# Rework of the kernel's tail: order of the last normalisation, the final residual adds, and the PE work around the last output-row transposes

A Trainium2 kernel in raw Bass, reviewed for correctness before it was run.

## The reference

~~~python
import jax, jax.numpy as jnp
from jax import lax
import numpy as np
D_MODEL = 1024
BATCH = 1
SEQ = 1024
DEPTH = 2
DEC_BATCH = 1
DEC_SEQ = 32
PAST_LEN = 256
CHUNK = 64
A_CHUNK = 128
D_A = D_MODEL // 2
A_HEADS = 4
A_HEAD_DIM = D_A // A_HEADS
D_B = D_MODEL // 2
B_HEADS = 8
B_HEAD_DIM = D_B // B_HEADS
B_CONV = 4
LRU_C = 8.0
D_C = D_MODEL
C_CONV = 3
D_FF = 4 * D_MODEL
N_EVEN = (DEPTH + 1) // 2
N_ODD = DEPTH // 2
D_IN_EVEN = 2 * D_A + 2 * D_B
EPS = 1e-6
kernel_name = "hybrid_gmlp_rglru_shortconv_stream_step"
def rmsnorm(x, g):
    xf = x.astype(jnp.float32)
    y = xf * lax.rsqrt(jnp.mean(xf * xf, axis=-1, keepdims=True) + EPS)
    return (y * g.astype(jnp.float32)).astype(x.dtype)
def causal_dwconv(x, buf, w):
    width = w.shape[0]
    T = x.shape[1]
    xf = jnp.concatenate([buf.astype(x.dtype), x], axis=1)
    y = w[0] * xf[:, 0:T]
    for k in range(1, width):
        y = y + w[k] * xf[:, k:k + T]
    return y, xf[:, -(width - 1):]
def spatial_gating(u, v, w_s, b_s):
    bsz, T, _ = v.shape
    L = min(T, A_CHUNK)
    n = T // L
    pos = jnp.arange(L)
    mask = (pos[None, :] // CHUNK) <= (pos[:, None] // CHUNK)
    w = jnp.where(mask[None], w_s[:, :L, :L], 0).astype(v.dtype)
    vc = v.reshape(bsz, n, L, A_HEADS, A_HEAD_DIM)
    s = jnp.einsum('hij,bnjhc->bnihc', w, vc) + b_s[:, :L].T[None, None, :, :, None].astype(v.dtype)
    return u * s.reshape(bsz, T, D_A)
def rg_lru(x, h0, wa, ba, wx, bx, lam):
    bsz, T, _ = x.shape
    xh = x.reshape(bsz, T, B_HEADS, B_HEAD_DIM)
    r = jax.nn.sigmoid((jnp.einsum('bthi,hij->bthj', xh, wa).reshape(bsz, T, D_B) + ba).astype(jnp.float32))
    ig = jax.nn.sigmoid((jnp.einsum('bthi,hij->bthj', xh, wx).reshape(bsz, T, D_B) + bx).astype(jnp.float32))
    log_a = -LRU_C * r * jax.nn.softplus(-lam.astype(jnp.float32))
    a = jnp.exp(log_a)
    bterm = jnp.sqrt(-jnp.expm1(2.0 * log_a)) * ig * x.astype(jnp.float32)
    def combine(p, q):
        a1, b1 = p
        a2, b2 = q
        return a1 * a2, a2 * b1 + b2
    a_cum, b_cum = lax.associative_scan(combine, (a, bterm), axis=1)
    h = b_cum + a_cum * h0.astype(jnp.float32)[:, None]
    return h.astype(x.dtype), h[:, -1].astype(x.dtype)
def mixer_even(h, conv_buf, h0, w_in, v_gain, w_s, b_s, conv_w, conv_b, wa, ba, wx, bx, lam, w_out):
    z = h @ w_in
    u, v, xb, gb = jnp.split(z, [D_A, 2 * D_A, 2 * D_A + D_B], axis=-1)
    u = jax.nn.gelu(u)
    v = rmsnorm(jax.nn.gelu(v), v_gain)
    a_out = spatial_gating(u, v, w_s, b_s)
    xc, new_buf = causal_dwconv(xb, conv_buf, conv_w)
    hr, h_last = rg_lru(xc + conv_b, h0, wa, ba, wx, bx, lam)
    b_out = hr * jax.nn.gelu(gb)
    out = jnp.concatenate([a_out, b_out], axis=-1) @ w_out
    return out, v, new_buf, h_last
def mixer_odd(h, conv_buf, w_in, conv_w, w_out):
    bg, cg, xv = jnp.split(h @ w_in, 3, axis=-1)
    y, new_buf = causal_dwconv(cg * xv, conv_buf, conv_w)
    return (bg * y) @ w_out, new_buf
def trunk(x, b_conv, b_h, c_conv, p):
    v_rows, b_conv_new, b_h_new, c_conv_new = [], [], [], []
    for l in range(DEPTH):
        hn = rmsnorm(x, p['norm_mix_pre'][l])
        if l % 2 == 0:
            e = l // 2
            m, v, bc, bh = mixer_even(hn, b_conv[e], b_h[e], p['w_in_even'][e], p['a_v_gain'][e],
                                      p['a_w_s'][e], p['a_b_s'][e], p['b_conv_w'][e], p['b_conv_b'][e],
                                      p['b_wa'][e], p['b_ba'][e], p['b_wx'][e], p['b_bx'][e],
                                      p['b_lambda'][e], p['w_out_even'][e])
            v_rows.append(v)
            b_conv_new.append(bc)
            b_h_new.append(bh)
        else:
            o = l // 2
            m, cc = mixer_odd(hn, c_conv[o], p['c_w_in'][o], p['c_conv_w'][o], p['c_w_out'][o])
            c_conv_new.append(cc)
        x = x + rmsnorm(m, p['norm_mix_post'][l])
        hn = rmsnorm(x, p['norm_ffn_pre'][l])
        f = jnp.square(jax.nn.relu(hn @ p['mlp_up'][l])) @ p['mlp_down'][l]
        x = x + rmsnorm(f, p['norm_ffn_post'][l])
    return x, jnp.stack(v_rows), jnp.stack(b_conv_new), jnp.stack(b_h_new), jnp.stack(c_conv_new)
def setup_inputs(seed: int = 0) -> dict:
    key = jax.random.key(seed)
    ks = jax.random.split(key, 32)
    nrm = lambda k, shape, s: jax.random.normal(k, shape, jnp.float32) * s
    gain = lambda k, shape: 1.0 + 0.05 * jax.random.normal(k, shape, jnp.float32)
    a_init = jax.random.uniform(ks[19], (N_EVEN, D_B), jnp.float32, 0.9, 0.999)
    return {
        'x_prompt': nrm(ks[0], (BATCH, SEQ, D_MODEL), 1.0),
        'x_sample': nrm(ks[1], (DEC_BATCH, DEC_SEQ, D_MODEL), 1.0),
        'cache_b_conv': nrm(ks[2], (N_EVEN, DEC_BATCH, B_CONV - 1, D_B), 1.0),
        'state_b_h': nrm(ks[3], (N_EVEN, DEC_BATCH, D_B), 0.5),
        'cache_c_conv': nrm(ks[4], (N_ODD, DEC_BATCH, C_CONV - 1, D_C), 1.0),
        'norm_mix_pre': gain(ks[5], (DEPTH, D_MODEL)),
        'norm_mix_post': gain(ks[6], (DEPTH, D_MODEL)),
        'norm_ffn_pre': gain(ks[7], (DEPTH, D_MODEL)),
        'norm_ffn_post': gain(ks[8], (DEPTH, D_MODEL)),
        'w_in_even': nrm(ks[9], (N_EVEN, D_MODEL, D_IN_EVEN), D_MODEL ** -0.5),
        'a_v_gain': gain(ks[10], (N_EVEN, D_A)),
        'a_w_s': nrm(ks[11], (N_EVEN, A_HEADS, A_CHUNK, A_CHUNK), A_CHUNK ** -0.5),
        'a_b_s': 1.0 + 0.1 * jax.random.normal(ks[12], (N_EVEN, A_HEADS, A_CHUNK), jnp.float32),
        'b_conv_w': nrm(ks[13], (N_EVEN, B_CONV, D_B), B_CONV ** -0.5),
        'b_conv_b': nrm(ks[14], (N_EVEN, D_B), 0.01),
        'b_wa': nrm(ks[15], (N_EVEN, B_HEADS, B_HEAD_DIM, B_HEAD_DIM), B_HEAD_DIM ** -0.5),
        'b_ba': nrm(ks[16], (N_EVEN, D_B), 0.1),
        'b_wx': nrm(ks[17], (N_EVEN, B_HEADS, B_HEAD_DIM, B_HEAD_DIM), B_HEAD_DIM ** -0.5),
        'b_bx': nrm(ks[18], (N_EVEN, D_B), 0.1),
        'b_lambda': jnp.log(a_init) - jnp.log1p(-a_init),
        'w_out_even': nrm(ks[20], (N_EVEN, D_A + D_B, D_MODEL), (D_A + D_B) ** -0.5),
        'c_w_in': nrm(ks[21], (N_ODD, D_MODEL, 3 * D_C), D_MODEL ** -0.5),
        'c_conv_w': nrm(ks[22], (N_ODD, C_CONV, D_C), C_CONV ** -0.5),
        'c_w_out': nrm(ks[23], (N_ODD, D_C, D_MODEL), D_C ** -0.5),
        'mlp_up': nrm(ks[24], (DEPTH, D_MODEL, D_FF), D_MODEL ** -0.5),
        'mlp_down': nrm(ks[25], (DEPTH, D_FF, D_MODEL), D_FF ** -0.5),
    }
def reference(x_prompt, x_sample, cache_b_conv, state_b_h, cache_c_conv,
              norm_mix_pre, norm_mix_post, norm_ffn_pre, norm_ffn_post,
              w_in_even, a_v_gain, a_w_s, a_b_s, b_conv_w, b_conv_b, b_wa, b_ba, b_wx, b_bx,
              b_lambda, w_out_even, c_w_in, c_conv_w, c_w_out, mlp_up, mlp_down):
    p = dict(norm_mix_pre=norm_mix_pre, norm_mix_post=norm_mix_post,
             norm_ffn_pre=norm_ffn_pre, norm_ffn_post=norm_ffn_post,
             w_in_even=w_in_even, a_v_gain=a_v_gain, a_w_s=a_w_s, a_b_s=a_b_s,
             b_conv_w=b_conv_w, b_conv_b=b_conv_b, b_wa=b_wa, b_ba=b_ba, b_wx=b_wx, b_bx=b_bx,
             b_lambda=b_lambda, w_out_even=w_out_even, c_w_in=c_w_in, c_conv_w=c_conv_w,
             c_w_out=c_w_out, mlp_up=mlp_up, mlp_down=mlp_down)
    dt = x_prompt.dtype
    zb = jnp.zeros((N_EVEN, BATCH, B_CONV - 1, D_B), dt)
    zh = jnp.zeros((N_EVEN, BATCH, D_B), dt)
    zc = jnp.zeros((N_ODD, BATCH, C_CONV - 1, D_C), dt)
    y_prompt, _, bconv_p, bh_p, cconv_p = trunk(x_prompt, zb, zh, zc, p)
    y_sample, v_s, bconv_s, bh_s, cconv_s = trunk(x_sample, cache_b_conv, state_b_h, cache_c_conv, p)
    return (y_prompt, y_sample, v_s, bconv_p, bh_p, cconv_p, bconv_s, bh_s, cconv_s)
_drawn_inputs = setup_inputs
def setup_inputs(seed=0):
    import zlib
    import numpy as np
    out = dict(_drawn_inputs(seed))
    spreads = {}
    factors = {}
    for name, (base, spread) in spreads.items():
        noise = np.random.default_rng([zlib.crc32(name.encode()), seed]).standard_normal(out[name].shape)
        drawn = base * np.exp(spread * noise) if base else spread * noise
        out[name] = __import__('jax').numpy.asarray(drawn.astype(out[name].dtype))
    for name, factor in factors.items():
        out[name] = (out[name] * factor).astype(out[name].dtype)
    return out
~~~

## The kernel before

This version passed the check below.

Parts that the change does not touch are left out, as marked.

~~~python
from collections import namedtuple
from contextlib import ExitStack
import concourse.bass as bass
from concourse import mybir
P = 128
D = 1024
SEQ = 1024
DEC = 32
TOK = SEQ + DEC
NT = 3
TT = TOK // NT
KC = D // P
FF = 4096
GROUPS = FF // D
HALF = D // 2
HC = HALF // P
EPS = 1e-6
CB = 4
CC = 3
NJ = 4
JW = TT // NJ
NB = 6
M0, M1 = 6, 7
V_GAIN, V_CONV_B, V_BIAS, V_LAMBDA, V_H0 = 0, 64, 80, 92, 96
V_CONV_C, V_VALUE, V_ROWS = 100, 124, 128
V_FIRST = 16
G_MIX_PRE, G_FFN_PRE, G_MIX_POST, G_FFN_POST = 0, 2, 4, 6
PRE_GAIN = [G_MIX_PRE, G_FFN_PRE, G_MIX_PRE + 1, G_FFN_PRE + 1]
POST_GAIN = [G_MIX_POST, G_FFN_POST, G_MIX_POST + 1, G_FFN_POST + 1]
T_CONV_B, T_H, T_CONV_C, T_COLS = 0, 24, 32, 64
LB = (CB - 1) + SEQ + (CB - 1) + DEC
LV = LB - (CB - 1)
LT = LV // 3
LS = SEQ + CB - 1
PB = (CC - 1) + SEQ + (CC - 1) + DEC
PS = SEQ + CC - 1
F32 = mybir.dt.float32
F32R = mybir.dt.float32r
ALU = mybir.AluOpType
ACT = mybir.ActivationFunctionType
Unit = namedtuple("Unit", "load t src kind m")
Load = namedtuple("Load", "name row col slot free first")
EVEN_COLS = [8, 9, 10, 11, 4, 5, 6, 7, 12, 13, 14, 15, 0, 1, 2, 3]
EVEN_KINDS = ["xb"] * 4 + ["v"] * 4 + ["gb"] * 4 + ["u"] * 4
ROTATING = ("p0", "p1", "p2")
# ... lines 46 to 127 left out
def build(nc, A, O):
    UNITS, LOADS, START, OUT = plan()
    N_UNITS, N_LOADS = len(UNITS), len(LOADS)
    BLOCK = [o + 12 for o in OUT]
# ... lines 132 to 139 left out
    SCALAR_OUT = ("eo", "oo")
# ... lines 141 to 150 left out
    with ExitStack() as ctx:
# ... lines 152 to 160 left out
        def sem(name):
            return ctx.enter_context(nc.semaphore(name))
        CH = KC * TOK
# ... lines 164 to 238 left out
        def pt(buf, c, t):
            return buf[:, c * TOK + t * TT:c * TOK + t * TT + TT]
        def part(buf, k0, k1, t, c0=0, c1=TT):
            return tiles3(buf)[:, k0:k1, t * TT + c0:t * TT + c1]
        def rstd_wide(t, n, c0=0, c1=TT):
            return rstd[:, t * TT + c0:t * TT + c1].unsqueeze(1).to_broadcast([P, n, c1 - c0])
        def vec(i, rows=P):
# ... lines 246 to 265 left out
        W = [w_views(l.slot, i) for i, l in enumerate(LOADS)]
# ... lines 267 to 271 left out
        SLOTS = ROTATING + ("s", "x", "ha", "hb")
        fill = [sum(LOADS[j].slot == l.slot for j in range(i)) for i, l in enumerate(LOADS)]
        x_save = [nc.dram_tensor(f"x_save{u}", [P, CH], F32, kind="Internal").ap() for u in range(4)]
        ps = ctx.enter_context(nc.psum_tensor("ps", [P, 8, 512], F32))
# ... lines 276 to 369 left out
        NORM = {}
# ... lines 371 to 374 left out
        COLS_STEP = {("post", 0): (4, 5), ("post", 1): (8, 6), ("pre", 0): (10, 6), ("post", 2): (13, 3),
                     ("pre", 1): (16, 2), ("pre", 2): (20, 4)}
        SPREAD_STEP = {("post", 0): (5, 3), ("post", 1): (9, 5), ("pre", 0): (13, 1), ("post", 2): (14, 4),
                       ("pre", 1): (17, 5), ("pre", 2): (21, 6)}
        COL_AT, SPREAD_AT = {}, {}
# ... lines 380 to 383 left out
        OUT_LAST = [b + 4 * t + 3 for b in BLOCK for t in range(NT)] + [b - 1 for b in BLOCK]
        FIRST_TWO = [s + i for s in START[1:] for i in range(2)]
        EARLY_LOW = [UNITS[s].load + i for s in START[1:] for i in (2, 3)]
        GATE_STEPS = (((10, 5), (11, 0), (11, 3), (11, 6), (12, 1), (12, 4)),
# ... lines 388 to 390 left out
        CONV_AT = (8, 10, 14, 21)
        DECAY_AT = (12, 17, 23, 30)
        SCAN_AT = (13, 18, 24, 31)
        SPATIAL_FIRST = 31
        SPATIAL_BANK = [M1, M1] + [M0, M1] * 5
        GATE_AT = {at: (j, i) for j, steps in enumerate(GATE_STEPS) for i, at in enumerate(steps)}
        VALUE_AT = {(16 + 3 * c + (i + 1) // 2, (5, 1, 5)[i]): (c, i) for c in range(HC) for i in range(3)}
        SPATIAL_AT = {(SPATIAL_FIRST + i, 3): i for i in range(3 * HC)}
        SMALL_AT = set(GATE_AT) | set(VALUE_AT)
        MIX = [4, 5, 6, 7, 0, 1, 2, 3]
        TMP_NO = {n: i for i, n in enumerate(n for n, u in enumerate(UNITS) if u.kind in ("k2", "k0"))}
        UNIT_OF = {(u.kind, u.m, u.t): n for n, u in enumerate(UNITS) if u.kind in ("k1", "k2", "k0")}
# ... lines 403 to 409 left out
        def _(sp):
# ... lines 411 to 424 left out
            def save(u, t):
                sp.dma_start(part(x_save[u], 0, KC, t), part(f, 0, KC, t)).then_inc(x_saved, 16)
            xp = A["x_prompt"][0].rearrange("(n p) d -> p n d", p=P)
            for n in range(SEQ // P):
# ... lines 429 to 448 left out
            for l in range(4, N_LOADS):
                for b in range(3):
                    i = entry[b + 1]
                    if l in (i + 1, i + 4, i + 5):
                        t = (i + 1, i + 4, i + 5).index(l)
                        sp.wait_ge(x_new, 6 * b + 2 * t + 2)
                        save(b + 1, t)
                load(l)
# ... lines 457 to 468 left out
                if LOADS[l].slot == "x" and LOADS[l].col == 3:
                    b = START.index(max(s for s in START if s <= LOADS[l].free))
                    sp.wait_ge(x_saved, 48 * (b + 1))
                    for t in range(NT):
                        sp.dma_start(part(x_old, 0, KC, t), part(x_save[b], 0, KC, t)).then_inc(x_back[t], 16)
            yp = O["y_prompt"][0].rearrange("n (k c) -> n k c", c=P)
            ys = O["y_sample"][0].rearrange("n (k c) -> n k c", c=P)
# ... lines 476 to 489 left out
        def _(pool):
            nc.gpsimd.memset(ident[:, :], 0.0).then_inc(consts, 1)
            pool.wait_ge(consts, 1)
            nc.gpsimd.affine_select(out=ident[:, :], in_=ident[:, :], compare_op=ALU.not_equal, fill=1.0, base=0,
                                    pattern=[[-1, P]], channel_multiplier=1).then_inc(consts, 1)
            nc.gpsimd.memset(ones[:, :], 1.0).then_inc(consts, 1)
            nc.gpsimd.memset(eps[:, :], EPS).then_inc(consts, 1)
            nc.gpsimd.memset(xb_pad[:, :, 0:CB - 1], 0.0).then_inc(zeros, 1)
# ... lines 498 to 516 left out
            for n in TMP_NO:
                u = UNITS[n]
                c, t = u.m, u.t
                if u.kind == "k2":
# ... lines 521 to 525 left out
                    if c >= 4 and t == 0:
                        pool.wait_ge(cconv, 6 * (c - 1))
                        pool.wait_ge(ctails, 2 * (c - 1))
                    pool.wait_ge(evac_d, evac_no[UNIT_OF["k1", c, t]] + 1)
                    pool.wait_ge(evac_d, evac_no[n] + 1)
                    for (o0, w, tok, smp) in tile_pieces(t):
# ... lines 532 to 545 left out
        def _(pe):
            EVEN_ORDER = (4, 5, 6, 7, 0, 1, 2, 3)
            IN_ORDER = tuple(range(KC))
            def unit(n):
                u = UNITS[n]
                X = u.src == "X"
# ... lines 552 to 607 left out
            def col_sums(b, what, t):
# ... lines 609 to 614 left out
                for j in range(NJ):
                    c0 = t * TT + j * JW
                    last = nc.tensor.matmul(ps[0:JW, M0, j:j + 1], sq_sum[:, c0:c0 + JW], ones[:, 0:1],
                                            start=True, stop=True)
                last.then_inc(col, 1)
            def spread(b, what, t):
                n = NORM[b, what, t]
                pe.wait_ge(inverted, n + 1)
                wait(pe, rs_ready, n)
                for j in range(NJ):
                    last = nc.tensor.transpose(ps[:, M1, j * JW:(j + 1) * JW],
                                               rcol[0:JW, j:j + 1].to_broadcast([JW, P]), ident[0:JW, 0:JW])
                last.then_inc(bc, 1)
            def x_block(n, a):
                pe.wait_ge(x_in[n], 16)
                for k in range(KC):
                    last = nc.tensor.transpose(ps[:, a + k // 4, (k % 4) * P:(k % 4 + 1) * P],
                                               x_rows[:, n, k * P:(k + 1) * P], ident[:, :])
                last.then_inc(x0_t, 1)
            def rows_spread(n):
                pe.wait_ge(row_inv, n + 1)
                if n == 2:
                    pe.wait_ge(row_ok, 1)
                    last = nc.tensor.transpose(ps[:, M0, 0:DEC], row_rstd[0:DEC, 8:9].to_broadcast([DEC, P]),
                                               ident[0:DEC, 0:DEC])
                else:
                    for i in range(4):
                        m = 4 * n + i
                        last = nc.tensor.transpose(ps[:, (M0, M1)[n], i * P:(i + 1) * P],
                                                   row_rstd[:, m:m + 1].to_broadcast([P, P]), ident[:, :])
                last.then_inc(row_bc, 1)
            def gate(j, n):
# ... lines 647 to 653 left out
                wait(pe, gate_act, n)
                nc.tensor.matmul(ps[:, M0, 0:LT], gate_w[:, g, j, :], xc[j % 2][:, t * LT:(t + 1) * LT],
                                 start=True, stop=True).then_inc(gate_pe, 1)
            def values_to_rows(c, part_no):
                if part_no == 0:
# ... lines 659 to 661 left out
                if part_no < 2:
                    for n in range(4):
                        m = 4 * part_no + n
                        last = nc.tensor.transpose(ps[:, M1, n * P:(n + 1) * P], gelu[c % 2][:, m * P:(m + 1) * P],
                                                   ident[:, :])
                else:
                    last = nc.tensor.transpose(ps[0:DEC, M1, 0:P], gelu[c % 2][:, SEQ:TOK], ident[:, :])
                last.then_inc(vt_pe, 1)
            def spatial(n):
                h, part_no = n // 3, n % 3
                a = SPATIAL_BANK[n]
                if n == 0:
                    pe.wait_ge(v_ok, 9)
                    pe.wait_ge(ws_masked, 1)
                if n == 2:
                    pe.wait_ge(gate_act, 24)
                wait(pe, sgu_ok, n if n < 2 else n - 1)
                if part_no < 2:
                    for i in range(4):
                        last = nc.tensor.matmul(ps[:, a, i * P:(i + 1) * P],
                                                v_tok[:, 4 * part_no + i, h * P:(h + 1) * P], ws_t[:, h, :],
                                                start=True, stop=True)
                else:
                    last = nc.tensor.matmul(ps[:, a, 0:DEC], v_tok_s[:, h * P:(h + 1) * P], ws_t[0:DEC, h, 0:DEC],
                                            start=True, stop=True)
                last.then_inc(sgu_pe, 1)
            def out_rows(i, a):
                t, c0, n, rows = out_piece(i)
                pe.wait_ge(x_new, 18 + i + 1)
                for k in range(KC):
                    c = k * TOK + t * TT + c0
                    last = nc.tensor.transpose(ps[0:n, a + k // 4, (k % 4) * P:(k % 4 + 1) * P], f[:, c:c + n],
                                               ident[:, :])
                last.then_inc(o_pe, 1)
            X_BLOCK_AT = {(0, 3): (3, M0), (0, 7): (4, 4), (1, 4): (5, M0), (2, 0): (6, 4), (2, 5): (7, M0)}
            def between(n, i):
                if n < START[1]:
                    if (n, i) in X_BLOCK_AT:
                        m, a = X_BLOCK_AT[n, i]
                        if m == 3:
                            pe.wait_ge(c_ok, 1)
                        if m == 4:
                            pe.wait_ge(x0_a, 3)
                            pe.wait_ge(x0_b, 3)
                        if m > 4:
                            pe.wait_ge(x0_a, m - 1)
                            pe.wait_ge(x0_b, m - 1)
                        x_block(m, a)
                    if (n, i) == (4, 1):
                        pe.wait_ge(x_in[8], 16)
                        pe.wait_ge(x0_a, 8)
                        for k in range(KC):
                            last = nc.tensor.transpose(ps[:, M0, k * DEC:(k + 1) * DEC], x_rows_s[:, k * P:(k + 1) * P],
                                                       ident[0:DEC, 0:DEC])
                        last.then_inc(x0_t, 1)
                    if (n, i) == (4, 3):
                        pe.wait_ge(x0_b, 8)
                        pe.wait_ge(v_in2, 16 * N_VEC2)
                        nc.tensor.transpose(ps[:, M1, 0:V_ROWS], vec_rows[:, :], ident[:, :])
                        nc.tensor.transpose(ps[:, M1, P:P + CACHE_ROWS], cache_rows[:, :],
                                            ident[0:CACHE_ROWS, 0:CACHE_ROWS]).then_inc(c_t, 1)
                    if (n, i) == (3, 7):
                        pe.wait_ge(x0_a, 7)
# ... lines 725 to 733 left out
                    if (n, i) == (9, 4):
                        pe.wait_ge(s_in, 32)
                        pe.wait_ge(row_ok, 2)
                        for h in range(HC):
                            last = nc.tensor.transpose(ps[:, M1, h * P:(h + 1) * P], ws_raw[:, h, :], ident[:, :])
                        last.then_inc(ws_pe, 1)
                    if (n, i) in GATE_AT:
# ... lines 741 to 747 left out
                if (n, i) in SPREAD_AT:
                    spread(*SPREAD_AT[n, i])
                if (n, i) == (START[3] + 30, 3):
                    pe.wait_ge(tails, 4 * HC)
                    pe.wait_ge(ctails, 2 * KC)
                    nc.tensor.transpose(ps[0:T_COLS, M0, 0:P], tail[:, :], ident[:, :]).then_inc(t_pe, 1)
                if (n, i) == (BLOCK[3] + 10, 2):
                    pe.wait_ge(rs_ready, NORM[3, "post", 1] + 1)
                    out_rows(0, M0)
                if (n, i) == (BLOCK[3] + 10, 6):
                    pe.wait_ge(o_a, 1)
                    out_rows(1, M0)
            pe.wait_ge(warm, 1)
            for i in range(2):
                nc.tensor.matmul(ps[:, 5, 0:TT], tmp[0][:, 0:P], tmp[0][:, :], start=True, stop=True)
            pe.wait_ge(consts, 4)
            x_block(0, 0)
            x_block(1, 2)
            pe.wait_ge(v_in, 16)
            nc.tensor.transpose(ps[:, M1, 0:V_FIRST], vec_rows[0:V_FIRST, :], ident[0:V_FIRST, 0:V_FIRST]
                                ).then_inc(c_t, 1)
            x_block(2, 4)
            for n in range(N_UNITS):
                unit(n)
            B = BLOCK[3]
            pe.wait_ge(evac_d, evac_no[B + 7] + 1)
            out_rows(2, 0)
            pe.wait_ge(o_a, 2)
            col_sums(3, "post", 2)
            pe.wait_ge(evac_d, evac_no[B + 9] + 1)
            out_rows(3, 2)
            spread(3, "post", 2)
            pe.wait_ge(evac_d, evac_no[B + 11] + 1)
            out_rows(4, 4)
            pe.wait_ge(rs_ready, NORM[3, "post", 2] + 1)
            out_rows(5, M0)
            for i, a in LAST_ROWS:
                pe.wait_ge(o_a, i - 3)
                out_rows(i, a)
        @block.scalar
        def _(act):
            def high(l):
                act.wait_ge(w_in[LOADS[l].slot], (32 if LOADS[l].slot in ("ha", "hb") else 16) * (fill[l] + 1))
                nc.scalar.copy(W[l][0], W[l][2]).then_inc(w_high, 1)
            def rs_root(b, what, t):
                n = NORM[b, what, t]
                act.wait_ge(col, n + 1)
                wait(act, inverted, n)
                nc.scalar.activation(root[0:JW, :], ps[0:JW, M0, 0:NJ], ACT.Sqrt, bias=eps[0:JW, 0:1],
                                     scale=1.0 / D).then_inc(rooted, 1)
            def rs_copy(b, what, t):
                act.wait_ge(bc, NORM[b, what, t] + 1)
                nc.scalar.copy(rstd[:, t * TT:(t + 1) * TT], ps[:, M1, 0:TT]).then_inc(rs_ready, 1)
            def x_squares(u, t):
                for h in range(2):
                    act.wait_ge(x_new, 6 * (u - 1) + 2 * t + h + 1)
                    nc.scalar.activation(part(x_old, 4 * h, 4 * h + 4, t), part(f, 4 * h, 4 * h + 4, t),
                                         ACT.Square).then_inc(x_sq, 1)
            def x_part(u, t, k0, k1):
                for k in range(k0, k1):
                    if u > 0:
                        act.wait_ge(x_new, 6 * (u - 1) + 2 * t + k // 4 + 1)
                    nc.scalar.activation(pt(x_hi, k, t), pt(f, k, t), ACT.Identity,
                                         scale=gain(PRE_GAIN[u], k)).then_inc(x_high, 1)
# ... lines 812 to 841 left out
            def gather(i, a):
                t, c0, w, rows = out_piece(i)
                act.wait_ge(o_pe, i + 1)
                nc.scalar.copy(rows[0:w], ps[0:w, a:a + 2, :].rearrange("p b (k n) -> p (b k) n", k=4)
                               ).then_inc(o_a, 1)
            def turn_before(n):
                for b in range(4):
                    s = n - BLOCK[b]
                    if s == 4:
                        rs_root(b, "post", 0)
                    if s == 5:
                        rs_copy(b, "post", 0)
                    if s == 8:
                        rs_root(b, "post", 1)
                    if s == 9:
                        rs_copy(b, "post", 1)
# ... lines 858 to 912 left out
            def rows_copy(n):
                act.wait_ge(row_bc, n + 1)
                c0, w, a = ((0, 512, M0), (512, 512, M1), (SEQ, DEC, M0))[n]
                nc.scalar.copy(rstd[:, c0:c0 + w], ps[:, a, 0:w]).then_inc(row_ok, 1)
            row_squares(0)
            x_half(0)
            x_half(1)
            act.wait_ge(c_t, 1)
            nc.scalar.copy(vecs[:, 0:V_FIRST], ps[:, M1, 0:V_FIRST]).then_inc(c_ok, 1)
            x_half(2)
            act.wait_ge(w_in[LOADS[0].slot], 16)
# ... lines 924 to 947 left out
            act.wait_ge(c_t, 2)
            nc.scalar.copy(vecs[:, V_FIRST:V_ROWS], ps[:, M1, V_FIRST:V_ROWS]).then_inc(c_ok, 1)
            nc.scalar.copy(caches[:, :], ps[:, M1, P:P + CACHE_ROWS]).then_inc(c_ok, 1)
            row_squares(6)
            rows_copy(0)
# ... lines 953 to 999 left out
            def value_half(c, h):
                act.wait_ge(vt_pe, 3 * c + h + 1)
                if h < 2:
                    nc.scalar.copy(v_tok[:, 4 * h:4 * h + 4, c * P:(c + 1) * P],
                                   ps[:, M1, :].rearrange("p (n j) -> p n j", n=4)).then_inc(vt_ok, 1)
                else:
                    if c == 0:
                        act.wait_ge(row_ss, 9)
                    nc.scalar.copy(v_tok_s[:, c * P:(c + 1) * P], ps[0:DEC, M1, 0:P]).then_inc(vt_ok, 1)
            def value_roots():
                act.wait_ge(vt_ok, 12)
# ... lines 1011 to 1042 left out
            MIX_AT = {30: 0, 33: 1, 35: 2, 37: 3, 43: 4, 44: 5, 46: 6}
            def even_unit(n):
                if n == 9:
                    act.wait_ge(ws_pe, 1)
                    nc.scalar.copy(ws_t[:, :, :].rearrange("p h j -> p (h j)"), ps[:, M1, :]).then_inc(ws_ok, 1)
                for at in sorted(at for at in SMALL_AT if at[0] == n):
                    if at in GATE_AT:
# ... lines 1050 to 1084 left out
            def odd_unit(n):
                u = UNITS[n]
                c = u.m
                if u.kind == "k2" and u.t == 0:
                    odd_pad(c)
                if u.kind == "k0" and u.t == 0:
                    odd_tail(c)
                if u.kind == "k0":
                    act.wait_ge(y_mul, TMP_NO[n] + 1)
                    nc.scalar.copy(pt(h_hi, c, u.t), chunk_buf(cy, c)[:, u.t * TT:(u.t + 1) * TT]).then_inc(y_high, 1)
            for n in range(N_UNITS):
                if n == OUT[0]:
                    mix_part(7, 2)
                turn_before(n)
                kind = UNITS[n].kind
                if n < OUT[0]:
                    even_unit(n)
                if kind == "up":
                    up_unit(n)
                if kind in ("k1", "k2", "k0"):
                    odd_unit(n)
                if kind in ("eo", "oo", "dn3"):
                    out_unit(n)
                turn_after(n)
                if n == START[3] + 30:
                    act.wait_ge(t_pe, 1)
                    nc.scalar.copy(tail_rows[:, :], ps[0:T_COLS, M0, 0:P]).then_inc(t_ok, 1)
                if n == BLOCK[3] + 10:
                    gather(1, M0)
                for l in range(4, N_LOADS):
                    if high_at[l - 4] == n:
                        high(l)
            gather(2, 0)
            rs_root(3, "post", 2)
            gather(3, 2)
            rs_copy(3, "post", 2)
            gather(4, 4)
            gather(5, M0)
            for i, a in LAST_ROWS:
                t, c0, w, rows = out_piece(i)
                act.wait_ge(o_pe, i + 1)
                nc.scalar.copy(rows[0:w, 4:8, :], ps[0:w, a + 1, :].rearrange("p (k n) -> p k n", k=4)
                               ).then_inc(o_a, 1)
        @block.vector
        def _(dve):
            steps = [0]
            def link(ins):
                ins.then_inc(soft_ok, 1)
                steps[0] += 1
                dve.wait_ge(soft_ok, steps[0])
            def softplus():
                dve.wait_ge(soft_act, 2)
                e, z, z2, poly = soft[:, 1, :], soft[:, 2, :], soft[:, 3, :], soft[:, 4, :]
                link(nc.vector.tensor_scalar(soft[:, 0, :], e, 2.0, None, ALU.add))
                link(nc.vector.reciprocal(soft[:, 5, :], soft[:, 0, :]))
                link(nc.vector.tensor_tensor(z, e, soft[:, 5, :], ALU.mult))
                link(nc.vector.tensor_tensor(z2, z, z, ALU.mult))
                link(nc.vector.tensor_scalar(poly, z2, 1.0 / 15, 1.0 / 13, ALU.mult, ALU.add))
                for odd in (11, 9, 7, 5, 3, 1):
                    link(nc.vector.tensor_tensor(poly, poly, z2, ALU.mult))
                    link(nc.vector.tensor_scalar(poly, poly, 1.0 / odd, None, ALU.add))
                link(nc.vector.tensor_tensor(poly, poly, z, ALU.mult))
                link(nc.vector.tensor_scalar(soft[:, 6, :], vecs[:, V_LAMBDA:V_LAMBDA + HC], -1.0, 0.0, ALU.mult,
                                             ALU.max))
                link(nc.vector.scalar_tensor_tensor(soft[:, 6, :], poly, 2.0, soft[:, 6, :], ALU.mult, ALU.add))
                link(nc.vector.tensor_scalar(soft[:, 7, :], soft[:, 6, :], 4.0, None, ALU.mult))
                link(nc.vector.tensor_scalar(soft[:, 8, :], soft[:, 6, :], -8.0, None, ALU.mult))
# ... lines 1152 to 1161 left out
            def f_scale(b, t):
                dve.wait_ge(rs_ready, NORM[b, "post", t] + 1)
                if UNITS[BLOCK[b]].kind == "dn3":
                    dve.wait_ge(f_gained, (24 if b == 1 else 48) - 12 + 4 * (t + 1))
                else:
                    dve.wait_ge(evac_a, evac_no[BLOCK[b] + 4 * t + 3] + 1)
                if b < 3:
                    for h in range(2):
                        c = part(f, 4 * h, 4 * h + 4, t)
                        nc.vector.tensor_tensor(c, c, rstd_wide(t, 4), ALU.mult).then_inc(f_scaled, 1)
                else:
                    for s in range(3):
                        f_scale_last(3 * t + s)
            def f_scale_last(i):
                t, c0, n, rows = out_piece(i)
                c = part(f, 0, KC, t, c0, c0 + n)
                nc.vector.tensor_tensor(c, c, rstd_wide(t, KC, c0, c0 + n), ALU.mult).then_inc(f_scaled, 1)
            def x_add(b, t):
                dve.wait_ge(x_back[t], 16 * (b + 1))
                if b < 3:
                    for h in range(2):
                        dve.wait_ge(f_scaled, 6 * b + 2 * t + h + 1)
                        c = part(f, 4 * h, 4 * h + 4, t)
                        nc.vector.tensor_tensor(c, c, part(x_old, 4 * h, 4 * h + 4, t), ALU.add).then_inc(x_new, 1)
                else:
                    for s in range(3):
                        x_add_last(3 * t + s)
            def x_add_last(i):
                t, c0, n, rows = out_piece(i)
                dve.wait_ge(x_back[t], 64)
                dve.wait_ge(f_scaled, 18 + i + 1)
                c = part(f, 0, KC, t, c0, c0 + n)
                nc.vector.tensor_tensor(c, c, part(x_old, 0, KC, t, c0, c0 + n), ALU.add).then_inc(x_new, 1)
            def x_sum(u, t):
                dve.wait_ge(x_sq, 6 * (u - 1) + 2 * t + 2)
                n = 6 * (u - 1) + 2 * t
                for i, h in enumerate((4, 2)):
                    c = part(x_old, 0, h, t)
                    nc.vector.tensor_tensor(c, c, part(x_old, h, 2 * h, t), ALU.add).then_inc(x_tree, 1)
                    dve.wait_ge(x_tree, n + i + 1)
                nc.vector.tensor_tensor(sq_sum[:, t * TT:(t + 1) * TT], pt(x_old, 0, t), pt(x_old, 1, t), ALU.add
                                        ).then_inc(x_acc, 1)
            def x_low(u, t, k0, k1):
                if u > 0:
                    dve.wait_ge(x_acc, 3 * (u - 1) + t + 1)
                for k in range(k0, k1):
                    dve.wait_ge(x_high, 24 * u + 8 * t + k + 1)
                    nc.vector.scalar_tensor_tensor(pt(x_lo, k, t), pt(f, k, t), gain(PRE_GAIN[u], k),
                                                   pt(x_hi, k, t).bitcast(F32), ALU.mult, ALU.subtract
                                                   ).then_inc(x_ready, 1)
            def out_sum(n):
                u, i = UNITS[n], index[n]
                dst = sq_sum[:, u.t * TT:(u.t + 1) * TT]
                dve.wait_ge(f_sq, i + 1)
                if u.m == 0:
                    if i == 0:
                        dve.wait_ge(v_out, 16)
# ... lines 1219 to 1221 left out
                else:
                    wait(dve, f_acc, i)
                    nc.vector.tensor_tensor(dst, dst, tmp[n % 3][:, :], ALU.add).then_inc(f_acc, 1)
            def h_low(n):
                u = UNITS[n]
# ... lines 1227 to 1237 left out
            def evacuate(n):
# ... lines 1239 to 1251 left out
                if u.kind in ("dn", "dn3"):
                    dve.wait_ge(evac_d, evac_no[n - 48] + 1)
                    ins = nc.vector.tensor_tensor(pt(f, m, t), bank(n), pt(f, m, t), ALU.add)
                if u.kind == "xb":
                    scale = factors(n)
# ... lines 1257 to 1312 left out
            def convolve(j):
# ... lines 1314 to 1325 left out
                nc.vector.tensor_scalar(c[:, :], xb_pad[:, j, 0:LV], vec(V_CONV_B + j), vec(V_BIAS + j),
                                        ALU.mult, ALU.add).then_inc(conv, 1)
                for r in range(1, CB):
                    dve.wait_ge(conv, 4 * j + r)
                    nc.vector.scalar_tensor_tensor(c[:, :], xb_pad[:, j, r:r + LV], vec(V_CONV_B + r * HC + j),
                                                   c[:, :], ALU.mult, ALU.add).then_inc(conv, 1)
            def decay(j):
                dve.wait_ge(gate_act, 6 * j + 3)
                nc.vector.tensor_tensor(ig[j % 2][:, :], ig[j % 2][:, :], xc[j % 2][:, :], ALU.mult).then_inc(lru_mul, 1)
                dve.wait_ge(lru_act, 3 * j + 1)
                nc.vector.tensor_scalar(rc[:, :], rc[:, :], 0.5, 0.5, ALU.mult, ALU.add).then_inc(lru_dve, 1)
                dve.wait_ge(lru_dve, 4 * j + 1)
                dve.wait_ge(lru_act, 3 * j + 2)
# ... lines 1339 to 1341 left out
                nc.vector.scalar_tensor_tensor(lru_t[:, :], lru_t[:, :], 2.0, rc[:, :], ALU.subtract, ALU.mult,
                                               reverse0=True).then_inc(lru_dve, 1)
                dve.wait_ge(lru_dve, 4 * j + 3)
                nc.vector.tensor_scalar(rc[:, :], lru_t[:, :], 2.0, -1.0, ALU.mult, ALU.add).then_inc(lru_dve, 1)
                dve.wait_ge(lru_mul, 3 * j + 1)
                nc.vector.tensor_tensor(ig[j % 2][:, :], ig[j % 2][:, :], lru_t[:, :], ALU.mult).then_inc(lru_mul, 1)
            def scan(j):
# ... lines 1349 to 1353 left out
                nc.vector.tensor_tensor_scan(mixed[:, HC + j, 0:SEQ], rc[:, 0:SEQ], q[:, 0:SEQ], 0.0, ALU.mult,
                                             ALU.add).then_inc(scanned, 1)
                nc.vector.tensor_tensor_scan(mixed[:, HC + j, SEQ:TOK], rc[:, LS:LS + DEC], q[:, LS:LS + DEC],
                                             vec(V_H0 + j), ALU.mult, ALU.add).then_inc(scanned, 1)
            def value_norm():
                dve.wait_ge(v_rt, 2)
# ... lines 1360 to 1369 left out
            def spatial_bias(n):
# ... lines 1371 to 1377 left out
                if part_no < 2:
                    nc.vector.scalar_tensor_tensor(
                        mixed[:, h, part_no * 512:(part_no + 1) * 512].rearrange("p (n i) -> p n i", n=4),
                        ps[:, a, :].rearrange("p (n i) -> p n i", n=4), vec(V_VALUE + h),
                        bias_bc[:, h:h + 1, :].to_broadcast([P, 4, P]), ALU.mult, ALU.add).then_inc(sgu_ok, 1)
                else:
                    nc.vector.scalar_tensor_tensor(mixed[:, h, SEQ:TOK], ps[:, a, 0:DEC], vec(V_VALUE + h),
                                                   bias_bc[:, h, 0:DEC], ALU.mult, ALU.add).then_inc(sgu_ok, 1)
            def mix(i, t):
                ch, g = MIX[i], (i + 4) % 2
# ... lines 1388 to 1402 left out
            MUL_AT = {28: 0, 32: 1, 34: 2, 36: 3, 39: 4, 42: 5, 45: 6}
            MIX_LOW_AT = {32: 0, 35: 1, 37: 2, 39: 3, 44: 4, 45: 5, 47: 6}
# ... lines 1405 to 1465 left out
            def turn_after(n):
                for b in range(4):
# ... lines 1468 to 1487 left out
                    if s == 11:
                        low(entry + 2)
                        x_add(b, 1)
                        rs_inverse(b, "post", 2)
                        low(entry + 3)
                    if s == 14:
# ... lines 1494 to 1497 left out
            for n in range(N_UNITS):
# ... lines 1499 to 1507 left out
                    evacuate(n)
                if kind in SCALAR_OUT:
                    out_sum(n)
                if kind == "dn3" and n - 1 not in OUT_LAST and UNITS[n - 1].kind == "dn3":
                    out_sum(n - 1)
                if kind == "dn3" and n in OUT_LAST:
                    out_sum(n)
                if UNITS[n - 1].kind == "up" and n - 1 not in FIRST_TWO:
                    h_low(n - 1)
                for l in range(4, N_LOADS):
                    if low_at[l - 4] == n < OUT[0]:
                        low(l)
                if n < OUT[0]:
                    even_unit(n)
                turn_after(n)
                if n == START[2] + 11:
                    odd_convolve(0)
                if n == START[2] + 13:
                    odd_convolve(1)
                if kind == "k0" and UNITS[n].t == 0 and UNITS[n].m >= 2:
                    odd_convolve(UNITS[n].m)
                for l in range(4, N_LOADS):
                    if low_at[l - 4] == n >= OUT[0] and l not in EARLY_LOW:
                        low(l)
            rs_inverse(3, "post", 2)
            dve.wait_ge(rs_ready, NORM[3, "post", 2] + 1)
            dve.wait_ge(f_gained, 48)
            for i, a in LAST_ROWS:
                f_scale_last(i)
                x_add_last(i)
            for i, a in LAST_ROWS:
                t, c0, w, rows = out_piece(i)
                dve.wait_ge(o_pe, i + 1)
                nc.vector.tensor_copy(rows[0:w, 0:4, :], ps[0:w, a, :].rearrange("p (k n) -> p k n", k=4)
                                      ).then_inc(o_d, 1)
VEC_SRC = [("norm_ffn_pre", 2 * KC), ("norm_mix_post", 2 * KC), ("norm_ffn_post", 2 * KC), ("b_conv_w", CB * HC), ("b_conv_b", HC), ("b_ba", HC), ("b_bx", HC), ("b_lambda", HC), ("state_b_h", HC),
            ("c_conv_w", CC * KC), ("a_v_gain", HC)]
VEC_CACHES = [("cache_b_conv", (CB - 1) * HC), ("cache_c_conv", (CC - 1) * KC)]
N_VEC2 = len(VEC_SRC) + len(VEC_CACHES)
CACHE_ROWS = (CB - 1) * HC + (CC - 1) * KC
SOFT_STEPS = 5 + 12 + 5
LAST_ROWS = ((6, 0), (7, 2), (8, 4))
X_BANK = (0, 2, 4, M0, 4, M0, 4, M0)
_INS = ['x_prompt', 'x_sample', 'cache_b_conv', 'state_b_h', 'cache_c_conv', 'norm_mix_pre', 'norm_mix_post',
        'norm_ffn_pre', 'norm_ffn_post', 'w_in_even', 'a_v_gain', 'a_w_s', 'a_b_s', 'b_conv_w', 'b_conv_b', 'b_wa',
        'b_ba', 'b_wx', 'b_bx', 'b_lambda', 'w_out_even', 'c_w_in', 'c_conv_w', 'c_w_out', 'mlp_up', 'mlp_down']
_OUTS = [("y_prompt", (1, SEQ, D)), ("y_sample", (1, DEC, D)), ("v", (1, 1, DEC, HALF)),
         ("bconv_p", (1, 1, CB - 1, HALF)), ("bh_p", (1, 1, HALF)), ("cconv_p", (1, 1, CC - 1, D)),
         ("bconv_s", (1, 1, CB - 1, HALF)), ("bh_s", (1, 1, HALF)), ("cconv_s", (1, 1, CC - 1, D))]
def kernel(**inputs):
    import numpy as _np
    import concourse.bacc as _bacc
    from concourse import mybir as _mybir
    from concourse.bass_utils import run_bass_kernel_spmd as _run
    nc = _bacc.Bacc("TRN2", target_bir_lowering=False, num_devices=1)
    arrays, ins, outs = {}, {}, {}
    for name in _INS:
        a = _np.ascontiguousarray(inputs[name])
        arrays[f"in_{name}_dram"] = a
        ins[name] = nc.dram_tensor(f"in_{name}_dram", a.shape, _mybir.dt.from_np(a.dtype), kind="ExternalInput").ap()
    for name, shape in _OUTS:
        outs[name] = nc.dram_tensor(f"out_{name}_dram", shape, _mybir.dt.float32, kind="ExternalOutput").ap()
# ... lines 1570 to 1573 left out
~~~

## The change

The change shortens the end of the kernel. It spreads the last post-norm scale earlier on PE and ScalarE, and moves the residual add of piece 5 out of the block's `x_add` to just before the last inverse. The final add is split into two halves so that the transposes of piece 8 can start on the first four chunks. Small dummy matmuls into a scratch bank keep the PE clock up while it waits for the last rows.

~~~diff
--- before.py
+++ after.py
@@ -684,12 +684,17 @@
                 else:
                     last = nc.tensor.matmul(ps[:, a, 0:DEC], v_tok_s[:, h * P:(h + 1) * P], ws_t[0:DEC, h, 0:DEC],
                                             start=True, stop=True)
                 last.then_inc(sgu_pe, 1)
+            def keep_warm():
+                for i in range(2):
+                    nc.tensor.matmul(ps[:, M1, 0:P], ident[:, :], ones[:, :], start=True, stop=True)
             def out_rows(i, a):
                 t, c0, n, rows = out_piece(i)
                 pe.wait_ge(x_new, 18 + i + 1)
                 for k in range(KC):
+                    if (i, k) == (8, 4):
+                        pe.wait_ge(x_new, 18 + 10)
                     c = k * TOK + t * TT + c0
                     last = nc.tensor.transpose(ps[0:n, a + k // 4, (k % 4) * P:(k % 4 + 1) * P], f[:, c:c + n],
                                                ident[:, :])
                 last.then_inc(o_pe, 1)
@@ -773,17 +778,18 @@
             pe.wait_ge(evac_d, evac_no[B + 7] + 1)
             out_rows(2, 0)
             pe.wait_ge(o_a, 2)
             col_sums(3, "post", 2)
+            spread(3, "post", 2)
             pe.wait_ge(evac_d, evac_no[B + 9] + 1)
             out_rows(3, 2)
-            spread(3, "post", 2)
             pe.wait_ge(evac_d, evac_no[B + 11] + 1)
             out_rows(4, 4)
             pe.wait_ge(rs_ready, NORM[3, "post", 2] + 1)
             out_rows(5, M0)
             for i, a in LAST_ROWS:
                 pe.wait_ge(o_a, i - 3)
+                keep_warm()
                 out_rows(i, a)
         @block.scalar
         def _(act):
             def high(l):
@@ -1115,10 +1121,10 @@
                     if high_at[l - 4] == n:
                         high(l)
             gather(2, 0)
             rs_root(3, "post", 2)
+            rs_copy(3, "post", 2)
             gather(3, 2)
-            rs_copy(3, "post", 2)
             gather(4, 4)
             gather(5, M0)
             for i, a in LAST_ROWS:
                 t, c0, w, rows = out_piece(i)
@@ -1183,16 +1189,16 @@
                         dve.wait_ge(f_scaled, 6 * b + 2 * t + h + 1)
                         c = part(f, 4 * h, 4 * h + 4, t)
                         nc.vector.tensor_tensor(c, c, part(x_old, 4 * h, 4 * h + 4, t), ALU.add).then_inc(x_new, 1)
                 else:
-                    for s in range(3):
+                    for s in range(3 if t == 0 else 2):
                         x_add_last(3 * t + s)
-            def x_add_last(i):
+            def x_add_last(i, k0=0, k1=KC):
                 t, c0, n, rows = out_piece(i)
                 dve.wait_ge(x_back[t], 64)
                 dve.wait_ge(f_scaled, 18 + i + 1)
-                c = part(f, 0, KC, t, c0, c0 + n)
-                nc.vector.tensor_tensor(c, c, part(x_old, 0, KC, t, c0, c0 + n), ALU.add).then_inc(x_new, 1)
+                c = part(f, k0, k1, t, c0, c0 + n)
+                nc.vector.tensor_tensor(c, c, part(x_old, k0, k1, t, c0, c0 + n), ALU.add).then_inc(x_new, 1)
             def x_sum(u, t):
                 dve.wait_ge(x_sq, 6 * (u - 1) + 2 * t + 2)
                 n = 6 * (u - 1) + 2 * t
                 for i, h in enumerate((4, 2)):
@@ -1528,14 +1534,18 @@
                     odd_convolve(UNITS[n].m)
                 for l in range(4, N_LOADS):
                     if low_at[l - 4] == n >= OUT[0] and l not in EARLY_LOW:
                         low(l)
+            x_add_last(5)
             rs_inverse(3, "post", 2)
             dve.wait_ge(rs_ready, NORM[3, "post", 2] + 1)
             dve.wait_ge(f_gained, 48)
-            for i, a in LAST_ROWS:
+            for i in (6, 7):
                 f_scale_last(i)
                 x_add_last(i)
+            f_scale_last(8)
+            x_add_last(8, 0, 4)
+            x_add_last(8, 4, 8)
             for i, a in LAST_ROWS:
                 t, c0, w, rows = out_piece(i)
                 dve.wait_ge(o_pe, i + 1)
                 nc.vector.tensor_copy(rows[0:w, 0:4, :], ps[0:w, a, :].rearrange("p (k n) -> p k n", k=4)
~~~

## The check

The check is the build for the chip, then a run in the instruction-level simulator with its race detector on. The run must end, and the outputs must be finite and agree with the reference within bounds. The ways it can end:

A. it passes
B. a data race: two accesses to the same memory (SBUF, PSUM or DRAM) that nothing orders, a PSUM bank conflict among them
C. a semaphore race: a wait that different increments can meet, or an increment or clear that is not ordered with a wait and can change what the wait sees
D. deadlock or hang: instructions wait on each other for ever, whether the build finds the cycle, the simulator stops, or the run times out
E. NaN or inf turns up in an output or on the way
F. wrong values: finite, but they differ from the reference by more than the check allows
G. a read of memory that was never written or still holds another tile's data, or an access out of bounds
H. the build refuses the kernel: no space, an operand or instruction that the hardware rules do not allow, or a check of the builder such as low-precision accumulation
I. the chip stops the program with an error

## The review, before the run

**PSUM bank M1 in the tail (least trusted place).** `M0, M1 = 6, 7`. `keep_warm` writes `ps[:, M1, 0:P]`, which is bank 7, columns 0 to 127, all partitions. It runs before each `out_rows(i, a)` of `LAST_ROWS`, right after `pe.wait_ge(o_a, i - 3)`.

The previous user of bank 7 is not only the spread. `out_rows(5, M0)` transposes into `ps[0:n, a + k // 4, ...]`. With `a = 6`, chunks k = 0..3 land in bank 6 and chunks k = 4..7 land in bank 7. ScalarE then runs `gather(5, M0)`, which reads `ps[0:w, a:a + 2, :]`, that is, banks 6 and 7. So bank 7 holds live output data until gather 5 has finished.

The count of `o_a` shows what the wait covers. Each gather adds one: gather 0 gives 1 (PE waits for that before `out_rows(1, M0)`), gather 1 gives 2, gather 2 gives 3, gather 3 gives 4, gather 4 gives 5, gather 5 gives 6.
- Before piece 6, PE waits for `o_a` 3, so only gather 2 (banks 0, 1) is known done.
- Before piece 7, it waits for 4, which is gather 3 (banks 2, 3).
- Before piece 8, it waits for 5, which is gather 4 (banks 4, 5).

These waits were right for the banks of `LAST_ROWS = ((6, 0), (7, 2), (8, 4))`. None of them reaches 6, so none covers gather 5.

`out_rows(5, M0)` is followed on PE by `wait o_a >= 3` and then the two dummy matmuls. Gather 2 comes early on ScalarE, ahead of the root, the copy and gathers 3 and 4, so that wait is already met. The matmuls write bank 7 while gather 5 is still pending or reading.

Gather 5 waits for `o_pe` 6, which orders it after the transposes and not against the later matmuls. A PE write and a ScalarE read of the same bytes and bank are unordered. The Trainium skill's PSUM page also says that a TensorE write and a ScalarE read of one bank and quadrant at once is a collision.

If nothing flagged the race, chunk 4 of piece 5 could become 1.0 (identity times ones), giving finite wrong values in `y_prompt`.

**M1 against the spread.** `spread(3, "post", 2)` writes M1 after `pe.wait_ge(o_a, 2)`, so gather 1 is finished. `rs_copy` reads it, and PE waits for `rs_ready` before `out_rows(5, M0)`. Safe.

**M0 for the column sums.** `col_sums` still follows `o_a` 2. The root reads M0 before `inverted`, and PE passes `inverted` in the spread. Safe.

**Deadlock.** The PE spread now waits for DVE's inverse before `out_rows(3, 2)`. DVE's `rs_inverse` needs the root, and ScalarE issues that after gather 2. Gather 2 needs `out_rows(2, 0)`, which is before `col_sums` on PE. `x_add_last(5)` waits only for `x_back` and `f_scaled` 24, which DVE's own earlier `f_scale` supplies. No cycle is found.

**`x_new` counts.** The increments still arrive in order: pieces 0..2, then 3 and 4, then 5, 6, 7, 8a, 8b. That gives 18 + 10 = 28 at the end. Piece 5 is the sixth and `out_rows(5)` waits for 24. Piece 8 waits for 27 before chunks 0..3 and 28 before chunk 4. Both match.

**Split add.** `x_add_last(8, 0, 4)` and `(8, 4, 8)` cover disjoint chunks, and each waits for `f_scaled` 27. Safe.

**Operands.** `ones[:, :]` must be 128 columns wide to match `0:P`. Its declaration is not shown, and `ones[:, 0:1]` elsewhere does not settle the width. A one-column tile would be a shape error at build. Both operands are written before `consts` reaches 4, which PE awaited.

**Numerics.** The arithmetic of the norm and the adds is unchanged.

Chances: A 4%, B 83%, C 1%, D 2%, E 1%, F 4%, G 1%, H 4%, I 0%.

Forecast: B.

## The result

The version failed with a data race.

~~~text
PsumBankConflict: PSUM bank conflict (core 0): Activation READ(ps) and the earlier PE WRITE(ps) both use PSUM bank 7, partitions 0-31, and nothing orders them: the earlier instruction is PE instruction #13653 and engine Activation is only synchronized with PE instructions through #13651. Two engines may not access one 2048-byte PSUM bank within the same 32-partition quadrant at the same time, reads included and whether or not their bytes overlap (here partitions 0-127 on PE and 0-95 on Activation): the bank is one single-ported RAM per partition and the hardware does not arbitrate. On trn2 the NEFF runs to completion and NRT reports TRAINIUM_NC_ERROR_TYPE_PSUM_COLLISION (NRT_EXEC_COMPLETED_WITH_ERR, code 1004), a colliding read can return corrupted data and a colliding Activation or DVE write is mostly dropped; measured for every pairing of a PE write, an Activation read or write and a DVE read or write in one block, clean across quadrants and across banks. Order the two with a semaphore wait, or put them on different banks. (neuron-cc's scheduler fences such pairs, in a pass concourse does not run; Tile serializes the accesses to each PSUM bank.)
Prior Instruction I-15941 :  PE Matmult out=[dt.float32@ps_set+3584:[[4096, 128], [1, 128]]] in=[dt.float32@ones_62_set:[[128, 128], [1, 128]], dt.float32@ident_61_set:[[128, 128], [1, 128]]] start_tensor_calc=True stop_tensor_calc=True tile_size=(128, 128) tile_position=(0, 0) 
Current Instruction I-18341 : ACT TensorCopy wait:S[o_pe]>=6 out=[dt.float32@x_hi_raw_74_set+128:[[8448, 96], [1056, 8], [1, 128]]] in=[dt.float32@ps_set+3072:[[4096, 96], [1, 1024]]]  update:S[o_a]++1
~~~

## The repair

A later version passed the same check. Against the failing version:

~~~diff
--- before.py
+++ after.py
@@ -679,21 +679,21 @@
                 if part_no < 2:
                     for i in range(4):
                         last = nc.tensor.matmul(ps[:, a, i * P:(i + 1) * P],
                                                 v_tok[:, 4 * part_no + i, h * P:(h + 1) * P], ws_t[:, h, :],
                                                 start=True, stop=True)
                 else:
                     last = nc.tensor.matmul(ps[:, a, 0:DEC], v_tok_s[:, h * P:(h + 1) * P], ws_t[0:DEC, h, 0:DEC],
                                             start=True, stop=True)
                 last.then_inc(sgu_pe, 1)
-            def keep_warm():
+            def keep_warm(a):
                 for i in range(2):
-                    nc.tensor.matmul(ps[:, M1, 0:P], ident[:, :], ones[:, :], start=True, stop=True)
+                    nc.tensor.matmul(ps[:, a, 0:P], ident[:, :], ones[:, :], start=True, stop=True)
             def out_rows(i, a):
                 t, c0, n, rows = out_piece(i)
                 pe.wait_ge(x_new, 18 + i + 1)
                 for k in range(KC):
                     if (i, k) == (8, 4):
                         pe.wait_ge(x_new, 18 + 10)
                     c = k * TOK + t * TT + c0
                     last = nc.tensor.transpose(ps[0:n, a + k // 4, (k % 4) * P:(k % 4 + 1) * P], f[:, c:c + n],
                                                ident[:, :])
@@ -782,19 +782,19 @@
             spread(3, "post", 2)
             pe.wait_ge(evac_d, evac_no[B + 9] + 1)
             out_rows(3, 2)
             pe.wait_ge(evac_d, evac_no[B + 11] + 1)
             out_rows(4, 4)
             pe.wait_ge(rs_ready, NORM[3, "post", 2] + 1)
             out_rows(5, M0)
             for i, a in LAST_ROWS:
                 pe.wait_ge(o_a, i - 3)
-                keep_warm()
+                keep_warm(a)
                 out_rows(i, a)
         @block.scalar
         def _(act):
             def high(l):
                 act.wait_ge(w_in[LOADS[l].slot], (32 if LOADS[l].slot in ("ha", "hb") else 16) * (fill[l] + 1))
                 nc.scalar.copy(W[l][0], W[l][2]).then_inc(w_high, 1)
             def rs_root(b, what, t):
                 n = NORM[b, what, t]
                 act.wait_ge(col, n + 1)
~~~

## Why

The fault is the new `keep_warm`, which writes a fixed scratch bank: `nc.tensor.matmul(ps[:, M1, 0:P], ident[:, :], ones[:, :], start=True, stop=True)`. `M1` is bank 7, and at the place of the call that bank still holds output rows.

Shortly before the loop, PE runs `out_rows(5, M0)`. Its transposes go to `ps[0:n, a + k // 4, ...]` with `a` = 6, so chunks 0 to 3 land in bank 6 and chunks 4 to 7 in bank 7. ScalarE reads both banks in `gather(5, M0)`, whose source is `ps[0:w, a:a + 2, :]`.

Two waits bear on that read, and neither keeps PE off bank 7 until it ends.
- The gather's own wait, `act.wait_ge(o_pe, i + 1)`, is `o_pe` >= 6. It places the read after the piece 5 transposes and says nothing of later matmuls.
- PE's wait before the call is `pe.wait_ge(o_a, i - 3)`. Each gather adds one to `o_a`, so gather 5 brings it to 6. The three trips wait for 3, 4 and 5.

In the first trip, with `i` = 6, the wait for 3 is already met. PE has passed the wait on `rs_ready` for the last norm, and on ScalarE that `rs_copy` comes after `gather(2, 0)`. So nothing holds the dummy matmuls back behind gather 5.

The message agrees:
- The PE output starts at `ps_set+3584`. 3584 = 7 × 512, so this is bank 7, 128 columns, with `ones` and `ident` as inputs.
- The ScalarE copy waits for `S[o_pe]>=6`, reads 1024 elements from `ps_set+3072` = 6 × 512, which is banks 6 and 7, and then adds one to `o_a`. That is gather 5.
- The wait orders the copy after PE instruction #13651; the write is #13653. Eight transposes of piece 6 separate the dummies of the first trip from those of the second, so a distance of two puts #13653 in the first trip. Which of the two dummies it is depends on how waits are numbered, and the evidence does not settle that.

The second and third trips have the same gap, since 4 and 5 also fall short of 6. The message names one conflict and does not show them.

The repair makes the function `keep_warm(a)`, writes `ps[:, a, 0:P]`, and passes the bank of the piece that follows. With `LAST_ROWS = ((6, 0), (7, 2), (8, 4))` the dummies write banks 0, 2 and 4. The existing waits cover these: `o_a` 3 means gather 2 has left banks 0 and 1, 4 means gather 3 has left 2 and 3, and 5 means gather 4 has left 4 and 5. On the rows that are read, the dummy values are then overwritten by the transposes of the same trip on PE, and the readers wait for `o_pe` after those. This cures the fault, because the write now falls under a wait that was already there.

The earlier spread and `rs_copy`, the moved `x_add_last(5)`, the split add of piece 8 and its second wait all remain in the passing version, so they do not fail the check by themselves.

Waiting for `o_a` 6 ahead of the old `keep_warm` should also order the accesses, at the cost of holding PE until gather 5 ends. That is not run.

## On a chip

Yes, if the two overlap in time: the Trainium skill's PSUM page reports that a TensorE write and a ScalarE read of one bank and quadrant raise a collision error (status 1004) and mostly give the reader wrong data. Even without an exact overlap, by the code, a dummy matmul that lands before the copy replaces chunk 4 of piece 5 with ones, which goes to `y_prompt`. How often the timing would bring this about on a chip is not shown.

## The review in hindsight

The review was right. The deciding step was to ask who last used bank 7 and not to stop at the spread: "With `a = 6`, chunks k = 0..3 land in bank 6 and chunks k = 4..7 land in bank 7." It then counted `o_a` gather by gather and compared 3, 4 and 5 with the 6 that gather 5 produces. The message names the same pair of instructions.

It was also right that the first wait is already met. It argued this from gather 2 being early on ScalarE; the wait on `rs_ready` before `out_rows(5, M0)` proves it, because `rs_copy` follows gather 2 there.

The width of `ones` was left as a doubt, since its declaration is not printed. The message shows 128 columns, so the shape was sound.

## What to carry to other kernels

When a dummy or scratch matmul is added, treat its PSUM bank as a real write: list every access to that bank by another engine that may still be pending, including those that reach it as the second bank of a two-bank slice such as `a:a + 2`. Then compare the value the preceding wait reaches with the value the last reader produces. A wait sized for the next tile's banks need not protect any other bank, so consider putting a warm-up write in a bank that wait already frees, and check that the real writes then replace every dummy value a reader would take.
